# A change to a kernel

A Trainium2 kernel in Tile. Each change is traced through the code before it is run; then its result is given, and at the end why.

## The inputs

From the reference program:

~~~python
D_MODEL = 1024
BATCH = 1
SEQ = 2048
DEPTH = 1
D_MIX = D_MODEL
D_ATTN = D_MIX // 2
HEAD_DIM = 64
N_HEADS = D_ATTN // HEAD_DIM
N_KV_HEADS = 2
Q_PER_KV = N_HEADS // N_KV_HEADS
D_KV = N_KV_HEADS * HEAD_DIM
WINDOW = 128
BLOCK = 128
D_SSM = D_MIX - D_ATTN
SSM_GROUP = 16
N_SSM_GROUPS = D_SSM // SSM_GROUP
STATE = 64
D_IN = D_ATTN + 2 * D_KV + D_SSM
N_EXPERTS = 32
TOP_K = 4
D_FF = D_MODEL
SWIGLU_LIMIT = 7.0
SWIGLU_ALPHA = 1.702
EPS = 1e-6
NEG_INF = -1e30
kernel_name = "hybrid_swa_s5_moe_adaln_block"
~~~

The reference program's inputs, by name, type and shape:

~~~text
x: float32 [1, 2048, 1024]
c: float32 [1, 1024]
w_ada: float32 [1, 1024, 6144]
b_ada: float32 [1, 6144]
norm_mix: float32 [1, 1024]
w_in: float32 [1, 1024, 1280]
b_in: float32 [1, 1280]
q_norm: float32 [1, 64]
k_norm: float32 [1, 64]
sinks: float32 [1, 8]
lam_re: float32 [1, 32, 64]
lam_im: float32 [1, 32, 64]
log_dt: float32 [1, 32]
b_re: float32 [1, 32, 64, 16]
b_im: float32 [1, 32, 64, 16]
c_re: float32 [1, 32, 16, 64]
c_im: float32 [1, 32, 16, 64]
d_skip: float32 [1, 512]
w_glu: float32 [1, 512, 512]
b_glu: float32 [1, 512]
attn_out_norm: float32 [1, 512]
ssm_out_norm: float32 [1, 512]
w_out: float32 [1, 1024, 1024]
norm_ffn: float32 [1, 1024]
w_router: float32 [1, 1024, 32]
b_router: float32 [1, 32]
w_gate_up: float32 [1, 32, 1024, 2048]
b_gate_up: float32 [1, 32, 2048]
w_down: float32 [1, 32, 1024, 1024]
b_down: float32 [1, 32, 1024]
~~~

## The kernel

This version passes the check below. Parts that the changes do not touch are left out, as marked.

~~~python
import math
from contextlib import ExitStack
import numpy as np
import concourse.bass as bass
import concourse.tile as tile
from concourse import mybir
from concourse.bass import ds
from concourse._compat import with_exitstack
F32 = mybir.dt.float32
F16 = mybir.dt.float16
I32 = mybir.dt.int32
U32 = mybir.dt.uint32
AF = mybir.ActivationFunctionType
OP = mybir.AluOpType
AX = mybir.AxisListType
PSUM = bass.MemoryType.PSUM
T = 2048
D = 1024
NT = T // 128
KD = D // 128
HQ, HKV, DH = 8, 2, 64
DQ, DKV, DU = 512, 128, 512
DIN = DQ + 2 * DKV + DU
NG, GH, NS = 32, 16, 64
NP = NG // 2
LC = 8
NC = 128
HALF = T // 2
E = 32
FF = 1024
EPS = 1e-6
SW = 64.0
PASS = ((0, 0), (0, 1), (1, 0))
# ... lines 34 to 42 stand in the diff
    V, A, G, PE = nc.vector, nc.scalar, nc.gpsimd, nc.tensor
    rawp = ctx.enter_context(tc.tile_pool(name="eraw", bufs=1, reuse_waits="tile"))
    wp = ctx.enter_context(tc.tile_pool(name="ew", bufs=1, reuse_waits="tile"))
    RAW = [rawp.tile([128, 2048], F32, name=f"raw{i}") for i in range(NRAW)]
    GU = [wp.tile([128, 8, 2, 256], F16, name=f"gu{j}") for j in range(4)]
    out2 = out.rearrange("t (h d) -> (t h) d", h=2)
    steps = []
    for e in range(UB + 2):
        steps += [(e, "g", j) for j in range(8)] + [(e, "d", j) for j in range(4)]
    pos = {s: i for i, s in enumerate(steps)}
    issued = [0]
    expert = {}
    def issue_to(i):
        while issued[0] < i:
            e, kind, j = steps[issued[0]]
            raw = RAW[issued[0] % NRAW]
            issued[0] += 1
            if kind == "g":
                nc.sync.dma_start(raw.rearrange("p (k f) -> p k f", k=8),
                                  wgu[ds(expert[e], 1)].rearrange("o (k p) f -> p (o k) f", p=128)[:, :, j * 256:(j + 1) * 256])
            else:
                nc.sync.dma_start(raw.rearrange("p (k f) -> p k f", k=2),
                                  wdn[ds(expert[e], 1)].rearrange("o (k p) f -> p (o k) f", p=128)[:, 2 * j:2 * j + 2, :])
    def piece(st):
        _, kind, j = st
        raw = RAW[pos[st] % NRAW]
        if kind == "g":
            return raw.rearrange("p (k f) -> p k f", k=8), GU[j][:, :, 0], GU[j][:, :, 1]
        return raw.rearrange("p (k f) -> p k f", k=2), WD[j][:, :, 0], WD[j][:, :, 1]
    def high(st):
        v, hi, lo = piece(st)
        A.activation(hi, v, AF.Copy, scale=SW)
    def low(st):
        v, hi, lo = piece(st)
        V.scalar_tensor_tensor(lo, v, SW, hi, op0=OP.mult, op1=OP.subtract)
        issue_to(pos[st] + NRAW + 1)
    xg = [wp.tile([128, 2048], F16, name=f"xg{t}") for t in range(2)]
    expert[0] = 0
    issue_to(NRAW)
# ... lines 82 to 88 stand in the diff
    while "go" not in ready:
        yield
    xp = ctx.enter_context(tc.tile_pool(name="ex", bufs=1, reuse_waits="tile"))
    xT = [xp.tile([128, 8, 512], F16, name=f"xT{i}") for i in range(2)]
    wp2 = ctx.enter_context(tc.tile_pool(name="ew2", bufs=1, reuse_waits="tile"))
    wk = ctx.enter_context(tc.tile_pool(name="ewk", bufs=2, reuse_waits="tile"))
    ps = ctx.enter_context(tc.tile_pool(name="eps", bufs=2, space=PSUM, reuse_waits="tile"))
    psl = ctx.enter_context(tc.tile_pool(name="epl", bufs=1, space=PSUM, reuse_waits="tile"))
    GU += [wp2.tile([128, 8, 2, 256], F16, name=f"gu{j}") for j in range(4, 8)]
    WD = [wp2.tile([128, 2, 2, 1024], F16, name=f"wd{j}") for j in range(4)]
    g2b, ut = ready["g2b"], ready["ut"]
    idx = [xp.tile([128, 4, 2], I32, name=f"idx{i}") for i in range(2)]
    bias = [xp.tile([128, 8, 2], F32, name=f"bias{i}") for i in range(2)]
    hx = xp.tile([128, 2], I32, name="hx")
    lidx = [xp.tile([128, 2, 2], I32, name=f"lidx{i}") for i in range(2)]
    pbit = xp.tile([128, 1], F32, name="pbit")
    pbiti = xp.tile([128, 1], I32, name="pbiti")
    xg += [xp.tile([128, 2048], F16, name=f"xg{t}") for t in (2, 3)]
# ... lines 107 to 112 stand in the diff
    def gather(ix, t):
        G.indirect_dma_start(out=xg[t], out_offset=None, in_=h2s, in_offset=bass.IndirectOffsetOnAxis(ap=ix[:, t, 0:1], axis=0),
                             bounds_check=T - 1, oob_is_err=False)
    puts = []
    def put(dst, src, ix, n):
        y = G.indirect_dma_start(out=dst, out_offset=bass.IndirectOffsetOnAxis(ap=ix, axis=0), in_=src, in_offset=None,
                                 bounds_check=n - 1, oob_is_err=False, compute_op=OP.add)
        for o in puts:
            tc.declare_no_dep(y.ins, o.ins, reason="other rows")
        puts.append(y)
    def transp(t):
        for q in range(2):
            p = ps.tile([128, 8, 128], F16, name="py")
            for k in range(8):
                PE.transpose(p[:, k], xg[t][:, q * 1024 + k * 128:q * 1024 + (k + 1) * 128], id16)
# ... lines 128 to 136 stand in the diff
        def highs(n):
            while ahead[0] < min(n, len(todo)):
                high(todo[ahead[0]])
                ahead[0] += 1
        def lows(n):
            for _ in range(n):
                low(todo[done[0]])
                done[0] += 1
                highs(done[0] + 1)
        return highs, lows, ahead, done
    def products(p, j, q, c0, c1):
        n = 0
        for kk in range(8):
            for wq, xq in PASS:
                PE.matmul(p[:, c0:c1], GU[j][:, kk, wq, q::2], xT[xq][:, kk, c0:c1], start=n == 0, stop=n == 23)
                n += 1
    def evac_last(k):
        li = lidx[k % 2]
        yl = wk.tile([128, 2, 512], F32, name="yo")
        for h in range(2):
            V.scalar_tensor_tensor(yl[:, h], pyL[h], li[:, h, 1:2].bitcast(F32), g2L if h == 0 else g2b[:, 512:], op0=OP.mult, op1=OP.mult)
# ... lines 158 to 175 stand in the diff
            G.tensor_scalar(li[:, 0, 0:1], hx[:, 0:1], 2.0, None, op0=OP.mult)
            G.tensor_tensor(li[:, 0, 0:1], li[:, 0, 0:1], pbiti, op=OP.add)
            G.tensor_copy(li[:, 0, 1:2], hx[:, 1:2])
            G.tensor_copy(g2L, g2h)
        else:
            for h in range(2):
# ... lines 182 to 188 stand in the diff
        todo, counts = plan(k)
        highs, lows, ahead, done = splitter(k)
        done[0] = counts[0]
        ahead[0] = counts[0] + 1
        junk = wk.tile([128, 1], F32, name="junk")
# ... lines 194 to 207 stand in the diff
            s = wk.tile([128, 512], F32, name="s", bufs=1)
            V.tensor_scalar(g[:, :W], pp[0][:, :W], bs[:, j, 0:1], 7 * SW, op0=OP.add, op1=OP.min)
            A.activation(s[:, :W], g[:, :W], AF.Sigmoid, scale=1.702 / SW)
            V.tensor_scalar(u[:, :W], pp[1][:, :W], bs[:, j, 1:2], 8 * SW, op0=OP.add, op1=OP.min)
            for f in behind:
                f()
            lows(counts[1 + j])
            V.tensor_tensor(g[:, :W], g[:, :W], s[:, :W], op=OP.mult)
            V.scalar_tensor_tensor(u[:, :W], u[:, :W], -6 * SW, g[:, :W], op0=OP.max, op1=OP.mult)
            A.activation(aT[0][:, j, :W], u[:, :W], AF.Copy, scale=1 / SW / SW)
# ... lines 218 to 243 stand in the diff
                        transp(0)
                    for i, (aq, wq) in enumerate(PASS):
                        for h in range(2):
                            PE.matmul(py[0][h * 64:h * 64 + M], aT[aq][:, kk, t * 128:t * 128 + M],
                                      WD[kk // 2][:, kk % 2, wq, h * 512:(h + 1) * 512], start=kk == 0 and i == 0, stop=kk == 7 and i == 2)
            else:
                order = [(h, kk) for kk in range(8) for h in range(2)] if t == 0 else [(h, kk) for h in range(2) for kk in range(8)]
                for i, o in enumerate(order):
                    if i == 8 and last:
                        transp(0)
                    mm(*o)
            if not last:
                yo = wk.tile([128, 1024], F32, name="yo")
                for h in range(2):
                    hs = slice(h * 512, h * 512 + 512)
                    V.scalar_tensor_tensor(yo[:, hs], py[h], ix[:, t, 1:2].bitcast(F32), g2b[:, hs], op0=OP.mult, op1=OP.mult)
                put(out, yo, ix[:, t, 0:1], T)
        assert done[0] == len(todo)
    SP, POOL = mybir.EngineType.SP, mybir.EngineType.Pool
    def value(i, c, top, engines):
        return nc.values_load(ut[0:1, ds(i * UC + c, 1)], engines=engines, min_val=0, max_val=top)
    G.iota(pbit, pattern=[[0, 1]], base=0, channel_multiplier=1, allow_small_or_imprecise_dtypes=True)
    G.tensor_scalar(pbit, pbit, 64.0, None, op0=OP.is_ge)
    G.tensor_copy(pbiti, pbit)
    table(0, 0, 0)
    for t in (2, 3):
        G.memset(xg[t], 0.0)
    for t in range(4):
        gather(idx[0], t)
    for h in range(2):
        A.activation(g2h[h * 64:h * 64 + 64], g2b[h * 64:h * 64 + 64, h * 512:h * 512 + 512], AF.Copy)
    G.memset(lidx[1], 0)
    G.memset(lidx[1][:, :, 0:1], 2 * T)
    G.tensor_copy(g2L, g2b[:, 0:512])
    for h in range(2):
        V.memset(pyL[h], 0.0)
    transp(0)
# ... lines 281 to 302 stand in the diff
    nc = tc.nc
    dbg = dbg or {}
    u_d = nc.dram_tensor("u_scratch", [T, DU], F32, kind="Internal").ap()
    at_d = nc.dram_tensor("attn_scratch", [T, 2 * DQ], F16, kind="Internal").ap()
    h2s = nc.dram_tensor("h2_scratch", [T, 2 * D], F16, kind="Internal").ap()
    tbl = nc.dram_tensor("slot_scratch", [E * T, 2], I32, kind="Internal").ap()
    bgd = nc.dram_tensor("bias_scratch", [E, 128, 16], F32, kind="Internal").ap()
    kp = ctx.enter_context(tc.tile_pool(name="const", bufs=1))
    id16 = kp.tile([128, 128], F16, name="id16")
    g2b = kp.tile([128, D], F32, name="g2b")
    mask = kp.tile([128, 2, 128], F32, name="mask")
    rows = dict(g2b=g2b, ut=mask[0:1].rearrange("p b k -> p (b k)").bitcast(I32)[:, :UC * (NUNIT + 1) + 1])
    ex = experts(ctx, tc, h2s, tbl, bgd, a["w_gate_up"][0], a["w_down"][0], rows, out.rearrange("o t d -> (o t) d"), id16)
    with tc.manual_schedule():
        mixer(tc, ctx, a, out, u_d, at_d, h2s, tbl, bgd, id16, g2b, mask, rows, ex, dbg, stop)
        rows["go"] = True
        if not stop:
            for _ in ex:
                pass
@with_exitstack
def mixer(mix: ExitStack, tc, ctx, a, out, u_d, at_d, h2s, tbl, bgd, id16, g2b, mask, rows, ex, dbg, stop):
    nc = tc.nc
    V, A, G, PE = nc.vector, nc.scalar, nc.gpsimd, nc.tensor
    mp = mix.enter_context(tc.tile_pool(name="mconst", bufs=1, side="right"))
    ps = mix.enter_context(tc.tile_pool(name="ps", bufs=8, space=PSUM))
    def bank(dt=F32):
        return ps.tile([128, 512 if dt == F32 else 1024], dt, name="bank")
    def flat(t):
        n = len(t.shape)
        return t if n == 2 else t.rearrange("p a b -> p (a b)") if n == 3 else t.rearrange("p a b c -> p (a b c)")
    jp = mp.tile([128, 128], I32, name="jp")
    G.iota(jp, pattern=[[1, 128]], base=0, channel_multiplier=-1)
    id32 = mp.tile([128, 128], F32, name="id32")
    V.tensor_scalar(id32, jp, 0.0, None, op0=OP.is_equal)
    V.tensor_scalar(id16, jp, 0.0, None, op0=OP.is_equal)
    tri16 = mp.tile([128, 128], F16, name="tri16")
    V.tensor_scalar(tri16, jp, 0.0, None, op0=OP.is_gt)
    ones16 = mp.tile([128, 128], F16, name="ones16")
    V.memset(ones16, 1.0)
    ones32 = mp.tile([128, 128], F32, name="ones32")
    V.memset(ones32, 1.0)
    def newton(pool, m, tag, fill=()):
        n = m.shape[1]
        v, y, t = (pool.tile([128, n], F32, name=tag + s) for s in "vyt")
        def other():
            if fill:
                fill.pop(0)()
        V.tensor_scalar(v, m, EPS, None, op0=OP.add)
        other()
        V.tensor_scalar(t.bitcast(I32), v.bitcast(I32), 1, None, op0=OP.logical_shift_right)
        V.tensor_scalar(v, v, -0.5, None, op0=OP.mult)
        V.tensor_scalar(y.bitcast(I32), t.bitcast(I32), -1.0, float(0x5F3759DF), op0=OP.mult, op1=OP.add)
        other()
        for _ in range(3):
            if n == 1:
                V.scalar_tensor_tensor(t, y, v, y, op0=OP.mult, op1=OP.mult)
            else:
                V.tensor_tensor(t, y, y, op=OP.mult)
                other()
                V.tensor_tensor(t, t, v, op=OP.mult)
            other()
            V.scalar_tensor_tensor(y, t, 1.5, y, op0=OP.add, op1=OP.mult)
            other()
        return y
    def bcast_load(dst, src_row, n, q=None):
        (q or nc.scalar).dma_start(dst, col_ap(src_row, 0, [[0, 128], [1, n]]))
    cols = mp.tile([128, 90], F32, name="cols")
    cs = mp.tile([128, 8], F32, name="cs")
    Dc = mp.tile([128, 32], F32, name="Dc")
    mod2 = mp.tile([128, 32], F32, name="mod2")
    tabs = mix.enter_context(ExitStack())
    tp = tabs.enter_context(tc.tile_pool(name="ssmtab", bufs=1, side="right"))
    FT = tp.tile([128, NP, 2, 128], F32, name="FT")
    GT = tp.tile([128, NP, 2, LC, GH], F32, name="GT")
    Kt = tp.tile([128, NP, 2, GH], F32, name="Kt")
    RC = tp.tile([128, NP, 129], F32, name="RC")
    RS = tp.tile([128, NP, 129], F32, name="RS")
    rho = tp.tile([128, NP], F32, name="rho")
    TTf = tp.tile([128, NP * 2 * LC * GH], F32, name="TT")
    TT = TTf.rearrange("q (p j t h) -> q p j t h", j=2, t=LC, h=GH)
# ... lines 383 to 402 left out
    st = [dict() for _ in range(NT)]
# ... lines 404 to 418 left out
    B0, B1 = (q.tile([128, NP, GH], F32, name=n_, bufs=2) for n_ in ("Fr", "Fi"))
# ... lines 420 to 456 left out
    def diag(dst, c0, n):
        for b in range(n):
            A.activation(dst[:, b * 128:b * 128 + 128], id32, AF.Copy, scale=cols[:, c0 + b:c0 + b + 1])
    def across(dst_of, src, n):
        for c0 in range(0, n, 512):
            c1 = min(n, c0 + 512)
            p = bank()
            PE.matmul(p[:, :c1 - c0], ones32, src[:, c0:c1], start=True, stop=True)
            dst_of(p[:, :c1 - c0], c0, c1)
    def from_cols(dst, c0, n):
        for b in range(0, n, 4):
            m = min(4, n - b)
            dg = pq0.tile([128, 512], F32, name="dg")
            diag(dg, c0 + b, m)
            across(lambda p, x0, x1: A.activation(dst[:, b * 128:b * 128 + m * 128], p, AF.Copy), dg[:, :m * 128], m * 128)
    def ada_first():
        for hf in (1, 0):
# ... lines 474 to 481 left out
            if hf:
                across(lambda p, c0, c1: V.scalar_tensor_tensor(A1b[:, c0:c1], p, 1.0, A1b[:, c0:c1], op0=OP.add, op1=OP.mult), acc[1], D)
            else:
                across(lambda p, c0, c1: A.activation(sh1b[:, c0:c1], p, AF.Copy), acc[0], D)
    blk = ((0, 512), (512, 768), (768, 1280))
    def load_win():
        first = [bank() for _ in blk]
        for k in range(KD):
# ... lines 490 to 494 left out
            for (c0, c1), p in zip(blk, first):
                for n, (xq, wq) in enumerate(PASS):
                    PE.matmul(p[:, :c1 - c0], st[0]["xT"][xq][:, k], wih[wq][:, k, c0:c1], start=k == 0 and n == 0, stop=k == 7 and n == 2)
        st[0]["proj"] = {c0: p for (c0, _), p in zip(blk, first)}
# ... lines 499 to 513 left out
    def eigen():
# ... lines 515 to 577 left out
        for _ in range(3):
# ... lines 579 to 637 left out
    def b_matrices():
# ... lines 639 to 652 left out
        def products(b, Fr, Fi, CB):
            pk = bank()
            for i in range(NBT):
                p_ = b * NBT + i
                pf = bank()
                for r, Fx in enumerate((Fr, Fi)):
                    fx = Fx[:, i].rearrange("q t h -> q (t h)")
                    PE.transpose(pf[:, r * 128:r * 128 + 128], fx, id32)
                    PE.matmul(pk[:, i * 32:i * 32 + 32], fx, CB[:, i, r].rearrange("q j h -> q (j h)"),
                              start=r == 0, stop=r == 1)
                A.activation(FT[:, p_].rearrange("q r n -> q (r n)"), pf[:, :256], AF.Copy)
            A.activation(Kt[:, b * NBT:b * NBT + NBT].rearrange("q p j h -> q (p j h)"), pk[:, :NBT * 32], AF.Copy)
        behind = None
        for b in range(NP // NBT):
            pb_ = slice(b * NBT, b * NBT + NBT)
            Fr, Fi = (q.tile(s4, F32, name=n_, bufs=2) for n_ in ("Fr", "Fi"))
            y1, y2 = (q.tile(s4, F32, name=n_) for n_ in ("y1", "y2"))
            CB = CBs[b % 2]
# ... lines 671 to 686 left out
            if behind:
                products(*behind)
            behind = b, Fr, Fi, CB
            yield
        products(*behind)
        yield
    def rotations():
        for _ in range(3):
# ... lines 695 to 720 left out
    def g_matrices():
        for b in range(NP // NBT):
            pb_ = slice(b * NBT, b * NBT + NBT)
            z1, z2 = (q.tile(s4, F32, name=n_) for n_ in ("z1", "z2"))
# ... lines 725 to 760 left out
    def run(g):
        for _ in g:
# ... lines 763 to 773 left out
    for n, _ in enumerate(af):
# ... lines 775 to 786 left out
    for _ in small:
# ... lines 788 to 793 left out
    for n, _ in enumerate(load_win()):
# ... lines 795 to 804 left out
    def proj(i, c0, c1):
        if "proj" in st[i]:
            return st[i]["proj"][c0]
        p = bank()
        n = 0
        for k in range(KD):
            for xq, wq in PASS:
                PE.matmul(p[:, :c1 - c0], st[i]["xT"][xq][:, k], wih[wq][:, k, c0:c1], start=n == 0, stop=n == 23)
# ... lines 813 to 937 left out
        of = st[i]["o"].rearrange("p h d -> p (h d)")
# ... lines 939 to 977 left out
    NB = 4
# ... lines 979 to 982 left out
    def toeplitz():
# ... lines 984 to 991 left out
        for t in range(LC):
# ... lines 993 to 995 left out
            dst, src = TT[:, :, :, t, :].rearrange("q p j h -> q (p j) h"), px.rearrange("q (g h) -> q g h", h=GH)
            (A.activation(dst, src, AF.Copy) if t % 2 else V.tensor_copy(dst, src))
            yield
    sb = [dict() for _ in range(NS_)]
# ... lines 1000 to 1012 left out
    for _ in range(8):
# ... lines 1014 to 1018 left out
    def more():
        next(ad, None)
        next(tables, None)
    for i in range(NT):
# ... lines 1023 to 1039 left out
        more()
# ... lines 1041 to 1049 left out
        first = mxs[:4]
        y = newton(aw, ms, "nw", first)
        run(f() for f in first)
# ... lines 1053 to 1064 left out
        more()
# ... lines 1066 to 1077 left out
        more()
        ms = nms
    tp_ = toeplitz()
    def shift(n):
        for _ in range(n):
# ... lines 1083 to 1123 left out
    sw = tabs.enter_context(tc.tile_pool(name="sw", bufs=2, side="right", reuse_waits="tile"))
# ... lines 1125 to 1157 left out
    def expert_bias(h):
        b32 = wst()
        nc.sync.dma_start(b32[:E, :], a["b_gate_up"][0][:, h * D:(h + 1) * D])
        yield
        for q_ in range(2):
            p = bank()
            for j in range(4):
                PE.transpose(p[:, j * E:(j + 1) * E], b32[:E, j * 256 + q_:j * 256 + q_ + 255:2], id32[:E, :E])
            V.tensor_scalar(bgu[:, :, h * 4:h * 4 + 4, q_].rearrange("p e j -> p j e"), p[:, :4 * E].rearrange("p (j e) -> p j e", j=4),
                            float(q_), SW, op0=OP.add, op1=OP.mult)
    def empty_table():
        yield
        te = wst().bitcast(I32).rearrange("p (s c) -> p s c", c=2)
        G.memset(te[:, :, 0], T)
        G.memset(te[:, :, 1], 0)
        nc.sync.dma_start(tbl.rearrange("(p s) c -> p s c", p=128), te)
    def weights():
# ... lines 1175 to 1178 left out
        while queue or active:
            for it in list(active):
                if next(it, 0) == 0:
                    active.remove(it)
# ... lines 1183 to 1188 left out
    def s_in(n):
# ... lines 1190 to 1199 left out
        c1, s1 = RC[:, pb_, 1:129], RS[:, pb_, 1:129]
        v3 = [x_.rearrange("p (a c) -> p a c", a=NB) for x_ in pv_]
        sb[n]["m"] = m = [sw.tile([128, NB, NC + 1], F32, name="W", bufs=2)[:, :, 1:] if i % 2 else sw.tile(sh3, F32, name=f"m{i}", bufs=1) for i in range(4)]
        V.tensor_tensor(m[0], v3[0], c1, op=OP.mult)
        V.tensor_tensor(m[2], v3[0], s1, op=OP.mult)
        V.tensor_tensor(m[1], v3[1], s1, op=OP.mult)
        V.tensor_tensor(m[3], v3[1], c1, op=OP.mult)
# ... lines 1207 to 1220 left out
    def s_rot(n):
        hf, b = divmod(n, NP // NB)
        pb_ = slice(b * NB, b * NB + NB)
        Z = sb[n]["Z"]
        sb[n]["X"] = X = [sw.tile([128, NB, NC + 1], F32, name=f"X{i}") for i in range(2)]
        W = sw.tile([128, NB, NC + 1], F32, name="W", bufs=2), Z[1]
        c0, s0 = RC[:, pb_, :], RS[:, pb_, :]
        V.tensor_tensor(X[0], Z[0], c0, op=OP.mult)
        V.tensor_tensor(W[0], Z[1], s0, op=OP.mult)
        V.tensor_tensor(X[1], Z[0], s0, op=OP.mult)
        V.tensor_tensor(W[1], Z[1], c0, op=OP.mult)
        G.tensor_tensor(X[0], X[0], W[0], op=OP.subtract)
        G.tensor_tensor(X[1], X[1], W[1], op=OP.add)
# ... lines 1234 to 1236 left out
    def s_out(n):
# ... lines 1238 to 1240 left out
        for i in range(NB):
            for j in range(2):
                PE.matmul(po[j][:, i * 128:i * 128 + 128], U[:, i, j], TT[:, b * NB + i, j].rearrange("q t h -> q (t h)"),
# ... lines 1244 to 1267 left out
    for _ in wts:
# ... lines 1269 to 1278 left out
    sh2b, A2b = (oc.tile([128, D], F32, name=n_) for n_ in ("sh2b", "A2b"))
    wr32 = oc.tile([128, KD, E], F32, name="wr32")
    wrx = oc.tile([128, KD, 2, E], F16, name="wrx")
    brb = oc.tile([128, E], F32, name="brb")
    bd3 = oc.tile([96, D], F16, name="bd3")
    io32 = oc.tile([128, E], F32, name="io32")
# ... lines 1285 to 1288 left out
    base = oc.tile([128, E], F32, name="base")
    spacer = oc.tile([1, 1], F32, name="spc")
    def late_constants():
# ... lines 1292 to 1299 left out
        bcast_load(brb, a["b_router"], E, nc.sync)
# ... lines 1301 to 1310 left out
        G.iota(io32, pattern=[[1, E]], base=0, channel_multiplier=0, allow_small_or_imprecise_dtypes=True)
# ... lines 1312 to 1320 left out
        V.tensor_scalar(uj[:, 3:4], pi_, float(T), None, op0=OP.mult)
# ... lines 1322 to 1331 left out
    def transpose_hl(src, n, name, eng, bufs=2):
# ... lines 1333 to 1346 left out
    ot = [dict() for _ in range(NT)]
    def o_load(i):
        hf, t = divmod(i, LC)
        ot[i]["at"] = at = ow.tile([128, 2, DQ], F16, name="at")
# ... lines 1351 to 1369 left out
    def out_half(i, k0, src, hs=range(2)):
        for h in hs:
            for k in range(4):
                for xq, wq in PASS:
                    first, last = k0 + k == 0 and (xq, wq) == PASS[0], k0 + k == 7 and (xq, wq) == PASS[2]
                    PE.matmul(ot[i]["po"][h], src[:, xq, k], woh[wq][:, k0 + k, h * 512:h * 512 + 512], start=first, stop=last)
# ... lines 1376 to 1414 left out
    def logits(i):
        g, b = divmod(i, RB)
        if b == 0:
            lgx[g] = rt.tile([128, RB, 2 * E], F32, name="lgx")
# ... lines 1419 to 1423 left out
    rs_ = [dict() for _ in range(NT // RB)]
    scat = []
    sh4 = [128, RB, 4, E]
    def choose(g):
        i0 = g * RB
        r = rs_[g]
        lg = rt.tile([128, RB, E], F32, name="lg")
        V.tensor_tensor(lg, lgx[g][:, :, 0:E], lgx[g][:, :, E:], op=OP.add)
        V.scalar_tensor_tensor(lg, lg, 1 / SW, brb[:, None, :].to_broadcast([128, RB, E]), op0=OP.mult, op1=OP.add)
# ... lines 1433 to 1449 left out
        M = rt.tile([128, RB, E], F32, name="M")
        V.tensor_reduce(M, oh.rearrange("p b k e -> p b e k"), axis=AX.X, op=OP.add)
        r["M"] = M16 = rt.tile([128, RB, E], F16, name="M16")
# ... lines 1453 to 1459 left out
    def gains(g):
# ... lines 1461 to 1463 left out
        wf = rt.tile([128, RB, E], F32, name="wf")
        V.tensor_reduce(wf, ohp.rearrange("p b k e -> p b e k"), axis=AX.X, op=OP.add)
        r["w3"] = w3 = rt.tile([128, RB, 3, E], F16, name="w3")
# ... lines 1467 to 1469 left out
    def place(g):
# ... lines 1471 to 1474 left out
        PE.matmul(pp_[:, :RB * E], tri16, mv, start=True, stop=True)
        PE.matmul(pp_[:, 256:256 + RB * E], ones16, mv, start=True, stop=True)
        pos = rt.tile([128, RB, E], F32, name="pos")
        for b in range(RB):
            V.tensor_tensor(pos[:, b], base, pp_[:, b * E:b * E + E], op=OP.add)
            V.tensor_tensor(base, base, pp_[:, 256 + b * E:256 + b * E + E], op=OP.add)
# ... lines 1481 to 1485 left out
        V.scalar_tensor_tensor(si, r["ixf"], float(T), sl, op0=OP.mult, op1=OP.add)
# ... lines 1487 to 1618 left out
    col = lambda n_: rt.tile([128, 1], F32, name="u" + n_, bufs=1)
    b4 = rt.tile([128, E, 4], F32, name="b4", bufs=1)
    V.tensor_copy(b4, base[:, :, None].to_broadcast([128, E, 4]))
    p = bank()
    PE.matmul(p[:, 0:1], b4.rearrange("p e j -> p (e j)"), id32[:, 0:1], start=True, stop=True)
    n, m, s_, nj, va, row = (col(n_) for n_ in ("n", "m", "s", "nj", "va", "row"))
# ... lines 1625 to 1646 left out
    V.tensor_scalar(nj, nj, GRAIN / 2 - 0.5, 1.0 / GRAIN, op0=OP.add, op1=OP.mult)
# ... lines 1648 to 1652 left out
    V.tensor_scalar(ct[0:1], p[0:1, 128:129], UB / 2 - 0.5, 1.0 / UB, op0=OP.add, op1=OP.mult)
# ... lines 1654 to 1671 left out
def kernel(**inputs):
# ... lines 1673 to 1681 left out
    out = nc.dram_tensor("out_0_dram", (1, T, D), F32, kind="ExternalOutput").ap()
# ... lines 1683 to 1686 left out
~~~

## The check

Each version is built for the chip and then run in the instruction-level simulator with its race detector on. The run must end, and the outputs must be finite and agree with the reference within bounds. A version can fail by a data race, a semaphore race, a deadlock, NaN or inf, wrong values, a read of memory that it has not written, or a refusal by the build. The simulator fills memory that was never written with NaN and refuses most reads of bytes that still belong to an earlier tile. Tile gives a tile its slot at its first write; tiles of one tag take their slots in the order in which the code first writes them, while other ready work may be reordered; a deadlock over slots is found when the kernel is built. The race detector takes semaphore waits and drains, with what follows from them, as order. Queue order serves between TensorE's matmuls and transposes, except in the row-tile case below; on another engine it does not order a compute instruction's write after an earlier compute instruction's read, whatever the distance. It also counts as data races, when nothing orders them, two engines on one PSUM bank and 32-partition quadrant, reads included; two matmuls from different row tiles of one tiling mode into one bank and quadrant; and two Pool instructions in which different Q7 cores both read or both write the same 16 partitions, the cores being counted from each operand's start partition. A wait on an engine's compute instruction covers its earlier compute instructions. Most reads of SBUF or PSUM bytes last written under another tensor's name are refused, padding included.

## Change 1, to the kernel above

~~~diff
--- before.py
+++ after.py
@@ -34,9 +34,10 @@
 def col_ap(src, off, ap):
     return bass.AP(tensor=src.tensor, offset=src.offset + off, ap=ap)
 NRAW = 4
-UB = 4
+UB = 6
 NUNIT = 48
 UC = 3
+STAGES = (2, 3, 5)
 GRAIN = 16
 def experts(ctx, tc, h2s, tbl, bgd, wgu, wdn, ready, out, id16):
     nc = tc.nc
@@ -82,7 +83,7 @@
     for t in range(2):
         G.memset(xg[t], 0.0)
     yield
-    for j in range(4):
+    for j in range(2):
         high((0, "g", j))
         low((0, "g", j))
         yield
@@ -107,6 +108,7 @@
     aT = [xp.tile([128, 8, 512], F16, name=f"aT{i}") for i in range(2)]
     g2L, g2h = (xp.tile([128, 512], F32, name=n_) for n_ in ("g2L", "g2h"))
     pyL = [psl.tile([128, 512], F32, name=f"pyL{h}") for h in range(2)]
+    PP = [[psl.tile([128, 512], F32, name=f"p{n_}{i}") for n_ in "gu"] for i in range(2)]
     def table(k, e, row):
         G.dma_start(idx[k], tbl[ds(row, 512)].rearrange("(t p) c -> p t c", p=128))
         G.dma_start(bias[k].rearrange("p j q -> p (j q)"), bgd[ds(e, 1)].rearrange("o p c -> p (o c)"))
@@ -128,9 +130,9 @@
             A.activation(xT[q][:, :, t * 128:(t + 1) * 128], p, AF.Copy)
     def plan(k):
         if k % 2 == 0:
-            return ([(k, "g", j) for j in range(4, 8)] + [(k, "d", j) for j in range(4)] + [(k + 1, "g", j) for j in range(8)],
-                    [2, 1, 1, 1, 1, 1, 1, 1, 1, 6])
-        return [(k, "d", j) for j in range(4)] + [(k + 1, "g", j) for j in range(4)], [1, 0, 1, 0, 1, 0, 1, 0, 1, 3]
+            return ([(k, "g", j) for j in range(2, 8)] + [(k, "d", j) for j in range(4)] + [(k + 1, "g", j) for j in range(8)],
+                    [2, 1, 1, 2, 1, 2, 1, 2, 1, 5])
+        return [(k, "d", j) for j in range(4)] + [(k + 1, "g", j) for j in range(2)], [2, 1, 0, 1, 0, 0, 0, 0, 0, 2]
     def splitter(k):
         todo, _ = plan(k)
         ahead, done = [0], [0]
@@ -158,18 +160,21 @@
         for h in range(2):
             put(out2, yl[:, h], li[:, h, 0:1], 2 * T)
         puts.clear()
-    def between(k):
+    def between(k, nxt, ahead):
         G.memset(lidx[k % 2], 0)
         G.memset(lidx[k % 2][:, :, 0:1], 2 * T)
+        table((k + 1) % 2, *nxt)
         highs, lows, _, _ = splitter(k)
         n = plan(k)[1][0]
+        evac_last(k + 1)
         highs(n)
-        pp = [ps.tile([128, 512], F32, name=n_) for n_ in ("pg", "pu")]
         for q in range(2):
-            products(pp[q], 0, q, 0, 128)
-        evac_last(k + 1)
+            products(PP[0][q], 0, q, 0, 128)
+        transp(1)
+        for q in range(2):
+            products(PP[1][q], 1, q, 0, 128)
         lows(n)
-        return pp
+        ahead()
     def last_rows(k, ix, t, half):
         li = lidx[k % 2]
         if half:
@@ -182,7 +187,7 @@
                 G.tensor_scalar(li[:, h, 0:1], ix[:, t, 0:1], 2.0, float(h), op0=OP.mult, op1=OP.add)
                 G.tensor_copy(li[:, h, 1:2], ix[:, t, 1:2])
             G.tensor_copy(g2L, g2b[:, 0:512])
-    def unit(k, W, first, nxt):
+    def unit(k, W):
         ix, bs = idx[k % 2], bias[k % 2]
         TT = (W + 127) // 128
         half = 0 < W % 128 <= 64
@@ -194,14 +199,27 @@
         A.activation(junk, pbit, AF.Sigmoid)
         behind = []
         for j in range(8):
-            pp = [ps.tile([128, 512], F32, name=n_) for n_ in ("pg", "pu")] if j else first
+            pp = PP[j % 2]
             if j == 0:
-                for t in range(1, TT):
-                    transp(t)
-                for t in range(1, TT):
+                def more(j, c0, c1):
                     for q in range(2):
-                        products(pp[q], 0, q, t * 128, min(W, t * 128 + 128))
-            else:
+                        products(PP[j][q], j, q, c0, c1)
+                if TT > 2:
+                    transp(2)
+                if TT > 1:
+                    more(0, 128, min(W, 256))
+                if TT > 3:
+                    transp(3)
+                    more(1, 128, 256)
+                if TT > 2:
+                    more(0, 256, min(W, 384))
+                if TT > 3:
+                    more(0, 384, W)
+                if TT > 1:
+                    more(1, 128 if TT < 4 else 256, W)
+                for t in range(4):
+                    gather(idx[(k + 1) % 2], t)
+            elif j > 1:
                 for q in range(2):
                     products(pp[q], j, q, 0, W)
             g, u = (wk.tile([128, 512], F32, name=n_) for n_ in "gu")
@@ -218,26 +236,25 @@
             behind = [lambda u=u, j=j: V.scalar_tensor_tensor(aT[1][:, j, :W], u[:, :W], 1 / SW / SW, aT[0][:, j, :W],
                                                               op0=OP.mult, op1=OP.subtract)]
             if j == 1:
-                table((k + 1) % 2, *nxt)
                 if half:
                     for h in range(2):
                         A.dma_start(hx[h * 64:h * 64 + 64], ix[0:64, TT - 1])
             if j == 2:
-                for t in range(4):
-                    gather(idx[(k + 1) % 2], t)
                 last_rows(k, ix, TT - 1, half)
         for f in behind:
             f()
         rest = counts[9]
         for t in range(TT):
             last = t == TT - 1
-            py = pyL if last else [ps.tile([128, 512], F32, name="py" if t % 2 == 0 else ("pg", "pu")[h]) for h in range(2)]
+            py = pyL if last else PP[t // 2] if t % 2 else [ps.tile([128, 512], F32, name="py") for h in range(2)]
             M = min(128, W - t * 128)
             def mm(h, kk):
                 for i, (aq, wq) in enumerate(PASS):
                     PE.matmul(py[h][:M], aT[aq][:, kk, t * 128:t * 128 + M], WD[kk // 2][:, kk % 2, wq, h * 512:(h + 1) * 512],
                               start=kk == 0 and i == 0, stop=kk == 7 and i == 2)
-            lows(rest * (t + 1) // TT - rest * t // TT)
+            if t < max(1, TT - 1):
+                m = max(1, TT - 1)
+                lows(rest * (t + 1) // m - rest * t // m)
             if last and half:
                 for kk in range(8):
                     if kk == 4:
@@ -281,22 +298,29 @@
     n = nc.values_load(ut[0:1, UC * (NUNIT + 1):], min_val=1, max_val=NUNIT // UB)
     with tc.For_i(0, n, iteration_sync="staggered") as it:
         expert.clear()
+        size = {}
+        def numbers(k):
+            i = it * UB + k
+            size[k] = value(i, 0, 512 // GRAIN, mybir.ALL_ENGINES)
+            expert[k + 1] = value(i + 1, 1, E - 1, [SP])
+        expert[0] = value(it * UB, 1, E - 1, [SP])
+        numbers(0)
         for k in range(UB):
-            if k:
+            if k in STAGES:
                 tc.stage_boundary()
-            i = it * UB + k
-            c_ = value(i, 0, 512 // GRAIN, mybir.ALL_ENGINES)
-            hint = tc.switch_hint({e: c_ for e in mybir.ALL_ENGINES}, 512 // GRAIN + 1, label=f"unit{k}")
-            expert[k] = value(i, 1, E - 1, [SP])
-            expert[k + 1] = value(i + 1, 1, E - 1, [SP])
-            nxt = value(i + 1, 1, E - 1, [POOL]), value(i + 1, 2, (E - 1) * T + 1536, [POOL])
+            hint = tc.switch_hint({e: size[k] for e in mybir.ALL_ENGINES}, 512 // GRAIN + 1, label=f"unit{k}")
+            i = it * UB + k + 1
+            nxt = value(i, 1, E - 1, [POOL]), value(i, 2, (E - 1) * T + 1536, [POOL])
             issued[0] = mark = pos[plan(k)[0][0]] + NRAW
-            first = between(k)
+            between(k, nxt, lambda: numbers(k + 1) if k + 1 < UB else None)
             mark = issued[0]
-            for c in tc.Switch(c_, 512 // GRAIN + 1, hint=hint):
+            for e in mybir.ALL_ENGINES:
+                if k + 1 in STAGES or k + 1 == UB:
+                    tc.previous_stage_wait(e)
+            for c in tc.Switch(size[k], 512 // GRAIN + 1, hint=hint):
                 if c:
                     issued[0] = mark
-                    unit(k, c * GRAIN, first, nxt)
+                    unit(k, c * GRAIN)
     evac_last(UB - 1)
 @with_exitstack
 def hybrid_block_kernel(ctx: ExitStack, tc: tile.TileContext, a, out, dbg=None, stop=None):
~~~

### Trace

1. Hunks in order.
- `UB` 4→6, `STAGES = (2, 3, 5)`: lengthens `steps`; trip bound `NUNIT // UB` = 8; the mixer's `ct` uses `UB`.
- Prologue splits 2 gate pieces instead of 4: `GU[0..1]`, `RAW`, `issued`.
- `PP`: four new [128,512] F32 tiles in `psl` (bufs=1, PSUM).
- `plan`: new `todo` and counts; `GU`, `WD`, `RAW`.
- `between`: takes over `table` and `transp(1)`, moves `evac_last` up, writes `PP[0]`, `PP[1]`, calls `ahead`.
- `unit` signature.
- j loop: `PP[j % 2]`, `more`, gathers at j=0; `xT`, `xg`, `idx`.
- `table` and gathers leave j=1 and j=2.
- Down loop: `py` choice, spread of `lows`.
- Main loop: `numbers`, stage boundaries, `previous_stage_wait`.

2. PSUM space. Before: `ps` tags py, pg, pu at bufs=2 make 6 banks, `pyL` 2, total 8. After: no printed line allocates pg or pu from `ps`, so py 2 + `pyL` 2 + `PP` 4 = 8. The Trainium skill, "PSUM — Partial Sum Buffer", gives 8 banks of 2 KiB per partition, and each tile is 2 KiB. It fits exactly. The names come out as pg0, pu0, pg1, pu1, all distinct.

3. Counts. Even k: `todo` has 6+4+8 = 18 entries, counts 2+1+1+2+1+2+1+2+1+5 = 18. Odd k: 4+2 = 6, counts 2+1+1+2 = 6. `assert done[0] == len(todo)` holds if `rest` is fully spent: m = max(1, TT−1) and t runs over 0..m−1. TT=4 gives 1+2+2 = 5; TT=1 gives 5 at t=0. The sum closes.

4. Does `highs` run correctly at unit entry? `between` does `highs(2)`, then `lows(2)`, which ends in `highs(done+1)` = `highs(3)`. `unit` sets `ahead[0] = counts[0] + 1` = 3. These agree.

5. Even k, is each piece complete before use? `todo` = g2..g7, d0..d3, g'0..g'7. `done` is 2 after `between` (g2, g3), then after j=0..7: 3, 4, 6, 7, 9, 10, 12, 13. Products j need gj low done, that is done ≥ j−1 before j starts. j=2: 4; j=4: 7; j=7: 10. All met. d3 is index 9, done at j=5, well before the down matmuls.

6. Even k, is a `GU` overwritten early? g'0 is index 10; its high comes when done reaches 10 (j=5), after `GU[0]` was last read at j=0. After j=6 done is 12: lows of g'0 and g'1, high of g'2. After j=7: high of g'3. g'4..g'7 fall in the down phase, after products 7. In `between`, the highs of g2, g3, g4 replace the pieces of unit k−1, which is finished. No clash.

7. Odd k. All eight `GU` were written in unit k−1. `todo` = d0..d3, g'0, g'1. `between` splits d0, d1 and the high of d2, after unit k−1's down phase. j=0: low d2, high d3. j=2: low d3, high g'0 into `GU[0]`, read last at j=0. Down phase: low g'0, high and low g'1. The next even unit needs g0 and g1 in `between`, and both are complete. The prologue supplies (0,g,0) and (0,g,1) for the first trip.

8. RAW ring. The prologue: `issue_to(4)`, then low of pos 0 and 1 issue up to 5 and 6. The loop sets `issued[0] = pos[(0,g,2)] + 4` = 6, matching. For k=1: first piece (1,d,0) has pos 20, mark 24; the last low of unit 0 is pos 19, issuing to 24. For k=5: last low (6,g,1) has pos 73, issuing to 78 = 72+6, and 72 mod 4 = 0, so slots agree across the back edge. Steps issued in unit k reach (k+1,d,3) at most for even k and (k+1,g,5) for odd k.

9. `expert` keys at trace time. `between(0)` issues pos 6, 7, expert 0, set before. `between(1)` issues pos 24, 25 = (2,g,0..1), needing `expert[2]`, set by `numbers(1)` at the end of `between(0)`. `between(2)` lows pos 26, 27 issue 30, 31, expert 2. `between(5)` issues (6,g,0..1), `expert[6]` from `numbers(5)` in `between(4)`. All keys exist. The index for `value(i+1, ...)` peaks at 47+1 = 48 = `NUNIT`, inside `ut`.

10. Column coverage of `PP`. `between` does columns 0:128 for j=0 and j=1. TT=4: PP[0] gets 128:256, 256:384, 384:W; PP[1] gets 128:256 and 256:W. TT=3: PP[0] 128:256, 256:W; PP[1] 128:W. TT=2: both 128:W. Each group of 24 matmuls closes before the next `start` in that bank; the same page states that a start clears bits, not data. `transp(2)` precedes the reads of columns 256+, `transp(3)` precedes `more(0, 384, W)`. `transp(1)` in `between` reads `xg[1]`, gathered in the previous unit or prologue; `transp(0)` comes from the previous unit's last tile. TensorE order covers the matmuls and transposes among themselves, and Tile tracks the `A.activation` copies into `xT` between them.

11. Gathers at j=0. They overwrite `xg[0..3]` after this unit's transposes, and read `idx[(k+1)%2]`, which `table` wrote in `between(k)`. `table` overwrites the `idx` and `bias` of unit k−1, whose last readers are its puts; `evac_last` reads `lidx`, not `idx`. Tile tracks these accesses. `xT` columns 0:128 are rewritten only at the last tile of the down phase.

12. Down phase `py`. TT=4: t=0 and t=2 take the two py slots, t=1 takes PP[0], t=3 `pyL`. `transp(0)` at the last tile takes py slots once the t=2 evacuations release them; those evacuations do not depend on it. No slot cycle. `PP[t // 2]` is only reached with t=1.

13. `evac_last(k+1)` reads `lidx[(k+1)%2]`, `pyL`, `g2L` of unit k−1, still before `last_rows(k)` rewrites `g2L`. For an empty unit (c=0), `lidx[k%2]` holds 2T and the put is dropped by `bounds_check`. `table` now runs even when unit k is empty; it reads `tbl` and `bgd`, written by the mixer. After the loop, `evac_last(5)` reads `lidx[1]`, matching k=5. With c=0 `between` reads `xT[:, :, 0:128]`, written by the `transp(0)` of the last non-empty unit or, before any such unit, of the prologue. Empty units presumably trail; the `ut` construction is left out.

14. Staggering. Three boundaries (k = 2, 3, 5) give four stages: units {0,1}, {2}, {3,4}, {5}. `previous_stage_wait` is called at k = 1, 2, 4, 5, once per stage per engine, before the stage's last Switch. `size[2]`, `size[3]`, `size[5]` are loaded one stage earlier into registers from `ut`, which the loop does not write. Cross-stage hazards on `PP`, `RAW`, `idx` lie between adjacent units, and Tile generates those waits. How the builder treats the late wait and the extra live registers is not in the printed lines.

15. Trip count. `UB / 2 - 0.5` = 2.5 times 1/6: for a count c, (c+2.5)/6 rounds to ceil(c/6): c=6 gives 1.42→1, c=7 gives 1.58→2, c=48 gives 8.42→8. No ties occur, so the inexact 1/6 is harmless. The rounding lines are left out.

16. Weighing. No printed line gives a certain fault: banks, counts, ring slots and column coverage all close. The riskiest new access is `transp(1)` and the `PP[1]` products in `between`, closed by the gathers of the previous unit and by the low of g'1 in the last `lows` of that unit. The residual risks are a race across stages or Switch arms and a builder refusal over registers or the stage waits. The forecast is a pass.

Verdict before the run: it passes the check (chance of passing: 66 in 100).

### Result

The version passed the check.

## Why change 1 passed

A near version deadlocked:

~~~text
DeadlockException: Deadlock detected!
Tile pg_11783 (needed by I-11785, InstMatmult from kernel.py::152) is waiting for a slot of tag 'pg' (without tag= or offset=, a tile's tag is its name) of pool 'eps' (bufs=2); all of that tag's slots are held by pg_11581, pg_11583.
If the tiles on a line above must be live at the same time, raise bufs= for their tag or give some of them another tag.
  line 1708, in kernel: with _tile.TileContext(nc) as tc:
~~~

From that version to this one (the hunks that bear on the fault; 3 others are left out):

~~~diff
--- before.py
+++ after.py
@@ -109,4 +109,5 @@
     g2L, g2h = (xp.tile([128, 512], F32, name=n_) for n_ in ("g2L", "g2h"))
     pyL = [psl.tile([128, 512], F32, name=f"pyL{h}") for h in range(2)]
+    PP = [[psl.tile([128, 512], F32, name=f"p{n_}{i}") for n_ in "gu"] for i in range(2)]
     def table(k, e, row):
         G.dma_start(idx[k], tbl[ds(row, 512)].rearrange("(t p) c -> p t c", p=128))
@@ -166,15 +167,13 @@
         highs, lows, _, _ = splitter(k)
         n = plan(k)[1][0]
-        pp = [[ps.tile([128, 512], F32, name=n_) for n_ in ("pg", "pu")] for _ in range(2)]
         evac_last(k + 1)
         highs(n)
         for q in range(2):
-            products(pp[0][q], 0, q, 0, 128)
+            products(PP[0][q], 0, q, 0, 128)
         transp(1)
         for q in range(2):
-            products(pp[1][q], 1, q, 0, 128)
+            products(PP[1][q], 1, q, 0, 128)
         lows(n)
         ahead()
-        return pp
     def last_rows(k, ix, t, half):
         li = lidx[k % 2]
@@ -201,9 +200,9 @@
         behind = []
         for j in range(8):
-            pp = [ps.tile([128, 512], F32, name=n_) for n_ in ("pg", "pu")] if j > 1 else first[j]
+            pp = PP[j % 2]
             if j == 0:
                 def more(j, c0, c1):
                     for q in range(2):
-                        products(first[j][q], j, q, c0, c1)
+                        products(PP[j][q], j, q, c0, c1)
                 if TT > 2:
                     transp(2)
@@ -248,5 +247,5 @@
         for t in range(TT):
             last = t == TT - 1
-            py = pyL if last else [ps.tile([128, 512], F32, name="py" if t % 2 == 0 else ("pg", "pu")[h]) for h in range(2)]
+            py = pyL if last else PP[t // 2] if t % 2 else [ps.tile([128, 512], F32, name="py") for h in range(2)]
             M = min(128, W - t * 128)
             def mm(h, kk):
~~~

The weak place is the gate/up PSUM that `between` fills before `tc.Switch` and that `unit` extends and reads inside an arm. The change now carries two pairs across that boundary, for j=0 and j=1.

In the near version `between` took both pairs from `ps`: `[[ps.tile(...) for n_ in ("pg", "pu")] for _ in range(2)]`. That fills both slots of tag `pg` in pool `eps` (bufs=2). Inside the arm, `if j > 1` asked for a third `pg`. The message states the rule: pg_11783 waits for a slot, and pg_11581 and pg_11583 hold them all. The waiting matmul I-11785 is likely the first of `products` at j=2. The holders are likely the two tiles from `between`, kept until the Switch ends, although the V reads at j=0 and j=1 finish with them. The kernel before the change carried one pair, so one slot stayed free to rotate.

The passing version allocates `PP` once in `psl` (bufs=1) as pg0, pu0, pg1, pu1. It reuses them through `pp = PP[j % 2]` and `PP[t // 2]`, so no `pg` or `pu` slot is requested inside an arm. PSUM holds py 2 + `pyL` 2 + `PP` 4 = 8 banks, the total in the Trainium skill, "PSUM — Partial Sum Buffer". The chip was not run.

The trace in hindsight. Step 2 decided it ("no printed line allocates pg or pu from `ps`"), but only as a bank count. No step asked whether tiles written before `tc.Switch` hold their slots through the arm, and step 16, which named `transp(1)` and the `PP[1]` products in `between` as the riskiest access, weighed only whether their inputs were ready.

Step 5 has one false number: "j=7: 10". `done` is 12 before j=7; 10 is its value before j=6. The need of 6 is still met.

Step 11 calls the puts the last readers of `idx` and `bias`. `bias` is last read by the `V.tensor_scalar` lines at j=7, and with TT=1 no put reads `idx`; the order still comes from Tile's tracking. Step 16 places the low of g'1 in the last `lows` of the previous unit. That holds where that unit is odd; in an even unit it falls at j=6, which is earlier still.

Step 13 guessed that empty units trail. Steps 13 and 15 rested on left-out lines (`ut`, the rounding), and step 14 on unprinted builder behaviour. The result settles step 14's doubts for these inputs in the simulator: the build accepted the registers and stage waits, and no race was reported.

To carry over. When a change writes pool tiles before a `tc.Switch` and reads them inside an arm, count how many slots of that tag they hold and check that any tile of the same tag allocated inside the arm still has a free slot under `bufs`.
